# Banded attention in the mixing phase: softmax division moved into the probability transposes, and the output norm done feature-major in place of a transposed-back pass

A Trainium2 kernel in Tile, reviewed for correctness before it was run.

## The reference

~~~python
import jax, jax.numpy as jnp
from jax import lax
import numpy as np
D_MODEL = 1024
BATCH = 1
SEQ = 1024
DEPTH = 1
DEC_BATCH = 8
DEC_SEQ = 8
PAST_LEN = 4096
PAGE_SIZE = 128
N_HEADS = 8
N_KV_HEADS = 2
HEAD_DIM = 64
GQA_GROUP = N_HEADS // N_KV_HEADS
WINDOW = 128
ATTN_WIDTH = N_HEADS * HEAD_DIM
KV_WIDTH = N_KV_HEADS * HEAD_DIM
SCALE = HEAD_DIM ** -0.5
HG_HEADS = 4
HG_DK = 128
HG_DV = 128
HG_KEY_WIDTH = HG_HEADS * HG_DK
HG_WIDTH = HG_HEADS * HG_DV
HG_CHUNK = 64
MIX_WIDTH = ATTN_WIDTH + HG_WIDTH
IN_SPLITS = [ATTN_WIDTH, KV_WIDTH, KV_WIDTH, HG_KEY_WIDTH, HG_KEY_WIDTH, HG_WIDTH, HG_WIDTH]
IN_WIDTH = sum(IN_SPLITS)
D_FF = 2816
EPS = 1e-6
kernel_name = "hymba_swa_sink_hgrn2_macaron_step"
def rms_norm(x, g):
    xf = x.astype(jnp.float32)
    y = xf * lax.rsqrt(jnp.mean(xf * xf, axis=-1, keepdims=True) + EPS)
    return (y * g.astype(jnp.float32)).astype(x.dtype)
def swiglu(x, w_gu, w_down):
    g, u = jnp.split(x @ w_gu, 2, axis=-1)
    return (jax.nn.silu(g) * u) @ w_down
def sink_probs(s, mask, sink):
    s = jnp.where(mask, s, -jnp.inf)
    sk = sink.astype(jnp.float32)[..., None, None]
    m = jnp.maximum(jnp.max(s, axis=-1, keepdims=True), sk)
    p = jnp.exp(s - m)
    den = jnp.sum(p, axis=-1, keepdims=True) + jnp.exp(sk - m)
    return p / den
def banded_window_attention(q, k, v, sinks):
    B, L = q.shape[:2]
    W = WINDOW
    nb = L // W
    qb = q.reshape(B, nb, W, N_KV_HEADS, GQA_GROUP, HEAD_DIM).astype(jnp.float32)
    def with_prev(a):
        a = a.reshape(B, nb, W, N_KV_HEADS, HEAD_DIM).astype(jnp.float32)
        prev = jnp.pad(a, ((0, 0), (1, 0), (0, 0), (0, 0), (0, 0)))[:, :-1]
        return jnp.concatenate([prev, a], axis=2)
    kk, vv = with_prev(k), with_prev(v)
    s = jnp.einsum('bnqhgd,bnkhd->bnhgqk', qb, kk) * SCALE
    qi = jnp.arange(W)[:, None]
    kj = jnp.arange(2 * W)[None, :]
    dist = qi + W - kj
    band = (dist >= 0) & (dist <= WINDOW)
    valid = (jnp.arange(nb)[:, None, None] > 0) | (kj >= W)[None]
    mask = band[None] & valid
    p = sink_probs(s, mask[:, None, None], sinks.reshape(N_KV_HEADS, GQA_GROUP))
    out = jnp.einsum('bnhgqk,bnkhd->bnqhgd', p, vv)
    keep = min(WINDOW, L)
    return out.reshape(B, L, ATTN_WIDTH).astype(q.dtype), k[:, L - keep:], v[:, L - keep:]
def cached_window_attention(q, k, v, sinks, k_buf, v_buf):
    Bd, Ld = q.shape[:2]
    Wb = k_buf.shape[1]
    kk = jnp.concatenate([k_buf.astype(k.dtype), k], axis=1)
    vv = jnp.concatenate([v_buf.astype(v.dtype), v], axis=1)
    s = jnp.einsum('bqhgd,bkhd->bhgqk', q.astype(jnp.float32), kk.astype(jnp.float32)) * SCALE
    dist = (Wb + jnp.arange(Ld))[:, None] - jnp.arange(Wb + Ld)[None, :]
    mask = (dist >= 0) & (dist <= WINDOW)
    p = sink_probs(s, mask, sinks.reshape(N_KV_HEADS, GQA_GROUP))
    out = jnp.einsum('bhgqk,bkhd->bqhgd', p, vv.astype(jnp.float32))
    return out.reshape(Bd, Ld, ATTN_WIDTH).astype(q.dtype), kk[:, Ld:], vv[:, Ld:]
def hgrn2_chunked(q, k, logf, v, s0):
    B, L = q.shape[:2]
    C = min(HG_CHUNK, L)
    n = -(-L // C)
    pad = n * C - L
    def prep(a):
        a = jnp.pad(a, ((0, 0), (0, pad), (0, 0), (0, 0)))
        return a.reshape(B, n, C, a.shape[2], a.shape[3]).transpose(1, 0, 3, 2, 4)
    qc, kc, gc, vc = prep(q), prep(k), prep(logf), prep(v)
    causal = jnp.tril(jnp.ones((C, C), dtype=bool))[:, :, None]
    def step(S, inp):
        qb, kb, gb, vb = inp
        G = jnp.cumsum(gb, axis=2)
        diff = G[:, :, :, None, :] - G[:, :, None, :, :]
        decay = jnp.exp(jnp.where(causal, diff, -jnp.inf))
        A = jnp.einsum('bhtk,bhsk,bhtsk->bhts', qb, kb, decay)
        o = jnp.einsum('bhts,bhsv->bhtv', A, vb) + jnp.einsum('bhtk,bhkv->bhtv', qb * jnp.exp(G), S)
        G_last = G[:, :, -1:, :]
        S = jnp.exp(G_last[:, :, 0, :])[..., None] * S + jnp.einsum(
            'bhsk,bhsv->bhkv', kb * jnp.exp(G_last - G), vb)
        return S, o
    S, o = lax.scan(step, s0, (qc, kc, gc, vc))
    o = o.transpose(1, 0, 3, 2, 4).reshape(B, n * C, q.shape[2], v.shape[3])[:, :L]
    return o, S
def setup_inputs(seed: int = 0) -> dict:
    key = jax.random.key(seed)
    ks = jax.random.split(key, 24)
    f32 = jnp.float32
    win_buf = min(WINDOW, PAST_LEN)
    def nrm(k, shape, scale):
        return jax.random.normal(k, shape, f32) * scale
    def gain(k, shape):
        return 1.0 + 0.02 * jax.random.normal(k, shape, f32)
    return {
        "x_prompt": nrm(ks[0], (BATCH, SEQ, D_MODEL), 1.0),
        "x_sample": nrm(ks[1], (DEC_BATCH, DEC_SEQ, D_MODEL), 1.0),
        "cache_k_win": nrm(ks[2], (DEPTH, DEC_BATCH, win_buf, N_KV_HEADS, HEAD_DIM), 1.0),
        "cache_v_win": nrm(ks[3], (DEPTH, DEC_BATCH, win_buf, N_KV_HEADS, HEAD_DIM), 1.0),
        "state_hgrn": nrm(ks[4], (DEPTH, DEC_BATCH, HG_HEADS, HG_DK, HG_DV), 0.5),
        "w_in": nrm(ks[5], (DEPTH, D_MODEL, IN_WIDTH), D_MODEL ** -0.5),
        "b_in": nrm(ks[6], (DEPTH, IN_WIDTH), 0.02),
        "attn_sinks": nrm(ks[7], (DEPTH, N_HEADS), 0.5),
        "attn_out_norm": gain(ks[8], (DEPTH, ATTN_WIDTH)),
        "hg_lb_logits": nrm(ks[9], (DEPTH + 1, HG_KEY_WIDTH), 0.1),
        "hg_out_norm": gain(ks[10], (DEPTH, HG_DV)),
        "w_out": nrm(ks[11], (DEPTH, MIX_WIDTH, D_MODEL), MIX_WIDTH ** -0.5),
        "ffn1_w_gu": nrm(ks[12], (DEPTH, D_MODEL, 2 * D_FF), D_MODEL ** -0.5),
        "ffn1_w_down": nrm(ks[13], (DEPTH, D_FF, D_MODEL), D_FF ** -0.5),
        "ffn2_w_gu": nrm(ks[14], (DEPTH, D_MODEL, 2 * D_FF), D_MODEL ** -0.5),
        "ffn2_w_down": nrm(ks[15], (DEPTH, D_FF, D_MODEL), D_FF ** -0.5),
        "norm_ffn1_pre": gain(ks[16], (DEPTH, D_MODEL)),
        "norm_ffn1_post": gain(ks[17], (DEPTH, D_MODEL)),
        "norm_mix_pre": gain(ks[18], (DEPTH, D_MODEL)),
        "norm_mix_post": gain(ks[19], (DEPTH, D_MODEL)),
        "norm_ffn2_pre": gain(ks[20], (DEPTH, D_MODEL)),
        "norm_ffn2_post": gain(ks[21], (DEPTH, D_MODEL)),
    }
def reference(x_prompt, x_sample, cache_k_win, cache_v_win, state_hgrn,
              w_in, b_in, attn_sinks, attn_out_norm, hg_lb_logits, hg_out_norm, w_out,
              ffn1_w_gu, ffn1_w_down, ffn2_w_gu, ffn2_w_down,
              norm_ffn1_pre, norm_ffn1_post, norm_mix_pre, norm_mix_post,
              norm_ffn2_pre, norm_ffn2_post):
    f32 = jnp.float32
    lb_all = jnp.cumsum(jax.nn.softmax(hg_lb_logits.astype(f32), axis=0), axis=0)
    def run_layer(x, l, attend, s0):
        B, L = x.shape[:2]
        x = x + 0.5 * rms_norm(swiglu(rms_norm(x, norm_ffn1_pre[l]), ffn1_w_gu[l], ffn1_w_down[l]),
                               norm_ffn1_post[l])
        h = rms_norm(x, norm_mix_pre[l])
        z = h @ w_in[l] + b_in[l]
        q, k, v, hq, hf, hi, hg = jnp.split(z, [int(c) for c in np.cumsum(IN_SPLITS)[:-1]], axis=-1)
        q = q.reshape(B, L, N_KV_HEADS, GQA_GROUP, HEAD_DIM)
        k = k.reshape(B, L, N_KV_HEADS, HEAD_DIM)
        v = v.reshape(B, L, N_KV_HEADS, HEAD_DIM)
        a, k_new, v_new = attend(q, k, v, attn_sinks[l])
        a = rms_norm(a, attn_out_norm[l])
        lb = lb_all[l].reshape(HG_HEADS, HG_DK)
        hq = jax.nn.silu(hq.reshape(B, L, HG_HEADS, HG_DK).astype(f32))
        f = lb + (1.0 - lb) * jax.nn.sigmoid(hf.reshape(B, L, HG_HEADS, HG_DK).astype(f32))
        o, S = hgrn2_chunked(hq, 1.0 - f, jnp.log(f),
                             hi.reshape(B, L, HG_HEADS, HG_DV).astype(f32), s0)
        o = rms_norm(o, hg_out_norm[l]) * jax.nn.silu(hg.reshape(B, L, HG_HEADS, HG_DV).astype(f32))
        o = o.reshape(B, L, HG_WIDTH).astype(x.dtype)
        mix = jnp.concatenate([a, o], axis=-1) @ w_out[l]
        x = x + rms_norm(mix, norm_mix_post[l])
        x = x + 0.5 * rms_norm(swiglu(rms_norm(x, norm_ffn2_pre[l]), ffn2_w_gu[l], ffn2_w_down[l]),
                               norm_ffn2_post[l])
        return x, k_new, v_new, S
    yp, ys = x_prompt, x_sample
    kp, vp, sp, kd, vd, sd = [], [], [], [], [], []
    for l in range(DEPTH):
        s0p = jnp.zeros((x_prompt.shape[0], HG_HEADS, HG_DK, HG_DV), f32)
        yp, k1, v1, s1 = run_layer(yp, l, banded_window_attention, s0p)
        kp.append(k1); vp.append(v1); sp.append(s1)
        def attend_cached(q, k, v, sinks, l=l):
            return cached_window_attention(q, k, v, sinks, cache_k_win[l], cache_v_win[l])
        ys, k2, v2, s2 = run_layer(ys, l, attend_cached, state_hgrn[l].astype(f32))
        kd.append(k2); vd.append(v2); sd.append(s2)
    return (yp, ys, jnp.stack(kp), jnp.stack(vp), jnp.stack(sp), jnp.stack(kd), jnp.stack(vd), jnp.stack(sd))
_drawn_inputs = setup_inputs
def setup_inputs(seed=0):
    import zlib
    import numpy as np
    out = dict(_drawn_inputs(seed))
    spreads = {}
    factors = {'attn_sinks': 8.0,
     'attn_out_norm': 18.904,
     'hg_out_norm': 26.673,
     'norm_ffn1_pre': 3.224,
     'norm_ffn1_post': 4.64,
     'norm_mix_post': 11.33,
     'norm_ffn2_pre': 20.51,
     'norm_ffn2_post': 34.126}
    for name, (base, spread) in spreads.items():
        noise = np.random.default_rng([zlib.crc32(name.encode()), seed]).standard_normal(out[name].shape)
        drawn = base * np.exp(spread * noise) if base else spread * noise
        out[name] = __import__('jax').numpy.asarray(drawn.astype(out[name].dtype))
    for name, factor in factors.items():
        out[name] = (out[name] * factor).astype(out[name].dtype)
    return out
~~~

## The kernel before

This version passed the check below.

Parts that the change does not touch are left out, as marked.

~~~python
from contextlib import ExitStack, nullcontext
import concourse.bass as bass
import concourse.tile as tile
from concourse import mybir
from concourse._compat import with_exitstack
from concourse.masks import make_identity
F32 = mybir.dt.float32
F32R = mybir.dt.float32r
I32 = mybir.dt.int32
U8 = mybir.dt.uint8
BF16 = mybir.dt.bfloat16
AF = mybir.ActivationFunctionType
ALU = mybir.AluOpType
PSUM = bass.MemoryType.PSUM
DRAM = bass.MemoryType.DRAM
P = 128
D = 1024
KC = D // P
DFF = 2816
NJ = DFF // P
NK = NJ // 2
WIDTH = [320, 384, 384]
BLK0 = [0, 2, 5]
NPB = [2, 3, 3]
NS = 64
EPS = 1e-6
NEG = -1e30
RS = -(3 / 256) ** (1 / 15)
MAGIC = -553590190
C_F1POST, C_MPRE, C_MPOST, C_F2PRE, C_F2POST, C_BIN, C_LB, C_HGN, C_AON = (
    0, 8, 16, 24, 32, 40, 62, 70, 71)
NROWS = 75
Z_K, Z_V, Z_HQ, Z_HF, Z_HI, Z_HG = 4, 5, 6, 10, 14, 18
LEVELS = [64, 32, 16, 8, 4, 2, 1]
NRAW = 3
WARM = 12
PLACE = ((0, 0, 1), (1, 0, 0))
TURNS = ((0, 0), (0, 1)), ((0, 2), (1, 0)), ((1, 1), (1, 2))
P1 = 1.0
@with_exitstack
def tile_step(ctx: ExitStack, tc: tile.TileContext, A: dict, O: list):
    nc = tc.nc
    V, S, G, PE = nc.vector, nc.scalar, nc.gpsimd, nc.tensor
    cp = ctx.enter_context(tc.tile_pool(name="cp", bufs=1))
    pp = ctx.enter_context(tc.tile_pool(name="pp", bufs=1))
    ps = ctx.enter_context(tc.tile_pool(name="ps", bufs=1, space=PSUM))
    dr = ctx.enter_context(tc.tile_pool(name="dr", bufs=1, space=DRAM))
# ... lines 48 to 51 left out
    def mmbank(s="mm"):
        return ps.tile([P, 512], F32, tag="mm", bufs=4, name=uid(s))
    def axbank(s="ax"):
        return ps.tile([P, 512], F32, tag="ax", bufs=4, name=uid(s))
    def hslot(n):
        w = WIDTH[n]
        return pp.tile([P, 4, w], F32R, tag=f"h{w}", bufs=8 if w == 384 else 4, name=uid("h"))
    def big(dt=F32, shape=(P, 4, 384)):
        return pp.tile(list(shape), dt, tag="big", bufs=12, name=uid("big"))
# ... lines 61 to 71 left out
    def rawslot(shape=(P, KC, P)):
        return pp.tile(list(shape), F32, tag="raw", bufs=NRAW, name=uid("raw"))
# ... lines 74 to 76 left out
    def tick():
        for name in list(streams):
            st = streams[name]
            st[2] += st[1]
            while st[2] >= 1.0:
                st[2] -= 1.0
                if next(st[0], "end") == "end":
                    del streams[name]
                    break
    def need(name):
        st = streams.pop(name, None)
        if st is not None:
            for _ in st[0]:
                pass
    mhalf = cp.tile([P, 8], F32, name="mhalf")
    V.memset(mhalf, -0.5)
    ident = cp.tile([P, P], F32, name="ident")
    make_identity(nc, ident)
    ones = cp.tile([P, P], F32, name="ones")
    V.memset(ones, 1.0)
    junk = cp.tile([P, 512], BF16, name="junk")
    omean = cp.tile([P, P], F32, name="omean")
    V.memset(omean, 1.0 / D)
    S.activation(junk[:, :P], ones, AF.Silu)
    cols = cp.tile([P, NROWS], F32, name="cols")
    f1pre = cp.tile([P, KC], F32, name="f1pre")
    halfpost = cp.tile([P, 16], F32, name="halfpost")
    nsinkb = cp.tile([P, 8], F32, name="nsinkb")
    amask = cp.tile([P, 192], F32, name="amask")
    amask1 = cp.tile([P, P], F32, name="amask1")
    smask = cp.tile([P, 136], F32, name="smask")
    ssink = cp.tile([P, 2], F32, name="ssink")
    seqm = cp.tile([P, 4], F32, name="seqm")
    lmask = {h: cp.tile([P, 32], U8, name=f"lm{h}") for h in LEVELS[2:]}
    ident32 = cp.tile([P, 32], F32, name="ident32")
    lb = cp.tile([P, 4], F32, name="lb")
    omlb = cp.tile([P, 4], F32, name="omlb")
    def gains():
        nc.sync.dma_start(cols, A["cols"])
        V.tensor_scalar(halfpost[:, 0:8], cols[:, C_F1POST:C_F1POST + 8], 0.5, None, op0=ALU.mult)
        V.tensor_scalar(halfpost[:, 8:16], cols[:, C_F2POST:C_F2POST + 8], 0.5, None, op0=ALU.mult)
    def mix_consts():
        nc.sync.dma_start(nsinkb, A["attn_sinks"].partition_broadcast(P))
        V.tensor_scalar(nsinkb, nsinkb, -1.0, None, op0=ALU.mult)
        nc.sync.dma_start(ssink, A["sample_sinks"])
        band = tmp2("band", (P, 256))
        V.memset(band, 0.0)
        G.affine_select(band, band, pattern=[[1, 256]], compare_op=ALU.is_ge, fill=NEG,
                        base=0, channel_multiplier=-1)
        G.affine_select(band, band, pattern=[[-1, 256]], compare_op=ALU.is_ge, fill=NEG,
                        base=P, channel_multiplier=1)
        V.tensor_copy(amask[0:64], band[0:64, 0:192])
        V.tensor_copy(amask[64:P], band[64:P, 64:256])
        V.tensor_copy(amask1, amask[:, 64:192])
        V.memset(amask1[0:64, 0:64], NEG)
        tmp = pp.tile([P, 8, P], I32, tag="big", bufs=12, name="mtmp")
        tf = pp.tile([P, 8, P], F32, tag="big", bufs=12, name="mtmpf")
        col, row, x = tmp[:, 0], tmp[:, 1], tmp[:, 2]
        G.iota(col, pattern=[[1, P]], base=0, channel_multiplier=0)
        G.iota(row, pattern=[[0, P]], base=0, channel_multiplier=1)
        s5 = tmp[:, 3, 0:32]
        V.tensor_scalar(s5, row[:, 0:32], 31, None, op0=ALU.bitwise_and)
# ... lines 139 to 152 left out
        tm2 = pp.tile([P, 4, 136], I32, tag="big", bufs=12, name="mtmp2")
        tf2 = pp.tile([P, 4, 136], F32, tag="big", bufs=12, name="mtmpf2")
# ... lines 155 to 163 left out
        e = cp.tile([P, 3, 4], F32, name="lbe")
# ... lines 165 to 190 left out
    def small():
        return pp.tile([P, 4, 8], F32, tag="small", bufs=10, name=uid("sm"))
# ... lines 193 to 196 left out
    def load_w(src, pool, tag, bufs, shape=(P, KC, P)):
        raw = rawslot(shape)
        nc.sync.dma_start(raw, src)
        hi = pool.tile(list(shape), F32R, tag=tag, bufs=bufs, name=uid(tag + "h"))
        lo = pool.tile(list(shape), F32R, tag=tag, bufs=bufs, name=uid(tag + "l"))
# ... lines 202 to 223 left out
    def rows_of(n, i):
        return min(P, WIDTH[n] - i * P)
    def new_h(n):
        return [[hslot(n), hslot(n)], [hslot(n), hslot(n)]]
    def tmp2(name, shape=(P, 512)):
        return pp.tile(list(shape), F32, tag="t2", bufs=8, name=uid(name))
    def mean_root(ss, dst=None):
        w = ss.shape[-1]
        bank = axbank("rb")
        y = tmp2("rt")[:, :w]
        x = bank[:, :w]
        made = PE.matmul(x, omean, ss, start=True, stop=True)
        t = tmp2("mt")[:, :w]
        V.tensor_scalar(y.bitcast(I32), x.bitcast(I32), -0.5, float(MAGIC), op0=ALU.mult, op1=ALU.add)
        S.activation(t, y, AF.Square)
        V.tensor_tensor(t, x, t, op=ALU.mult)
        V.scalar_tensor_tensor(y, t, -3.0 * RS ** 2, y, op0=ALU.add, op1=ALU.mult)
        S.activation(t, y, AF.Square)
        V.tensor_tensor(t, x, t, op=ALU.mult)
        q = tmp2("mq")[:, :w]
        V.scalar_tensor_tensor(q, t, -40.0 / 3 * RS ** 6, t, op0=ALU.add, op1=ALU.mult)
        end = V.scalar_tensor_tensor(x if dst is None else dst, q, 80.0 * RS ** 12, y, op0=ALU.add, op1=ALU.mult)
        return made, x, end
    def sum_squares(E, ss, sq, d):
        if d == 1:
            return V.scalar_tensor_tensor(ss, ss, EPS * D / P, sq, op0=ALU.add, op1=ALU.add)
        return E.tensor_tensor(ss, ss, sq, op=ALU.add)
    def bcast_steps(part, w, out, add=None):
        ss = tmp2("ss")
        for d in range(KC):
            if d == 0:
                S.activation(ss[:, :w], part(d), AF.Square)
                continue
            sq = tmp2("sq")
            S.activation(sq[:, :w], part(d), AF.Square)
            sum_squares(G if add else V, ss[:, :w], sq[:, :w], d)
            if d % 3 == 0 or add:
                yield
        yield
        if add:
            yield
            yield
        rb = mean_root(ss[:, :w])[1]
        yield
        yield
        out.append(rb)
        yield
    def post_t(y, xsrc, gpost, xdst=None):
# ... lines 272 to 274 left out
        rb = []
        yield from bcast_steps(part, w, rb)
        for d in range(KC):
            xt = tmp2("xt")
# ... lines 279 to 287 left out
    def pre_t(y, gpre, h):
# ... lines 289 to 294 left out
        for d in range(KC):
# ... lines 296 to 300 left out
            if d % 2:
                yield
    def row_rms(n, y, blocks, sm, dst=None):
        b0, b1 = blocks[0], blocks[-1] + 1
        if rows_of(n, b1 - 1) < P:
# ... lines 306 to 317 left out
        rsqrt(sm[:, 1, b0:b1], sm[:, 0, b0:b1], (sm[:, 2, b0:b1], sm[:, 3, b0:b1]))
    def gain_row(ap, scale, hf):
        g = tmp2("gb")
        nc.scalar.dma_start(g, ap[0:1, hf * 512:hf * 512 + 512].partition_broadcast(P))
        if scale is not None:
            V.tensor_scalar(g, g, scale, None, op0=ALU.mult)
        return g
    def half_n(y, hf, sm, gpost, scale):
        for i in range(3):
            S.activation(junk, y[hf][:, i], AF.Square, scale=D ** -0.5,
# ... lines 328 to 333 left out
    def post_n(n, y, sm, xsrc, xdst=None):
# ... lines 335 to 342 left out
        for i in range(3):
# ... lines 344 to 351 left out
            yield
    def pre_n(n, y, gpre, h, dst):
        w = WIDTH[n]
        sm = small()
# ... lines 356 to 390 left out
    def pre_x(n, y, gpre, part, SF):
# ... lines 392 to 402 left out
        if n == 2:
            yield from sums_s(part, SF)
    def pre_s(n, y, gpre, part, SF, dst=None):
        sm = small()
        row_rms(n, y, [0, 1, 2], sm, dst)
# ... lines 408 to 447 left out
    x1T = dr.tile([P, KC, WIDTH[0]], F32, name="x1T")
    x2T = dr.tile([P, KC, WIDTH[0]], F32, name="x2T")
    x1N = [dr.tile([384, D], F32, name=f"x1N{n}") for n in range(2)]
    x2N = [dr.tile([384, D], F32, name=f"x2N{n}") for n in range(2)]
# ... lines 452 to 480 left out
    def pre_first(x, gpre, h, raws, wts):
# ... lines 482 to 495 left out
        def weight(n, k, m, e="V"):
            if k == 0:
                tiles[n] = [pp.tile([P, KC, P], F32R, tag="wsp", bufs=8, name=uid("w")) for _ in range(2)]
# ... lines 499 to 562 left out
    CHAIN = {1: ("X", True, False), 6: ("X", False, False), 7: ("X", False, False), 4: ("X", False, True),
# ... lines 564 to 566 left out
    def make_ffn(wgu, wdn, h, tag):
        f = FFN()
        f.SF, f.ys, f.pool, f.root = {}, {}, None, None
        acts = dr.tile([P, NJ, WIDTH[0]], F32, name=f"act{tag}")
        FA = dr.tile([P, NK, 7, 384], F32, name=f"fa{tag}")
        FB = dr.tile([P, NK, 4, 512], F32, name=f"fb{tag}")
        FH = dr.tile([P, NK, 2, 512], F32, name=f"fh{tag}")
# ... lines 574 to 616 left out
        def factor(u, m):
# ... lines 618 to 635 left out
            if m in (1, 2, 3, 8):
                w = pp.tile([P, 2, 512], F32R, tag="wsp", bufs=8, name=uid("w"))
            else:
                w = f.pool.tile([P, 2, 512], F32R, tag="wf", bufs=4, name=uid("w"))
# ... lines 640 to 705 left out
        def in_place(m, k, t):
            if m in halves:
                hi = pp.tile([P, 512], F32R, tag="t2", bufs=8, name=uid("fh"))
# ... lines 709 to 723 left out
        AHEAD = 4
# ... lines 725 to 764 left out
        W, AC = {}, {}
        def kept_tile(i):
            return big(F32R) if i > 7 else hslot(1)
        def begin_down():
            W[0] = Ahead([lambda k=k, hf=hf: load_w(wdn[k * 256:(k + 1) * 256, hf * 512:hf * 512 + 512].rearrange(
                "(k p) m -> p k m", p=P), pp, "wsp", 8, (P, 2, 512)) for hf in range(2) for k in range(NK)])
            def act(k):
                t = kept_tile(k).rearrange("p (k l) w -> p k l w", k=2)[:, :, :, :WIDTH[0]]
                raw = f.pool.tile([P, 2, WIDTH[0]], F32, tag="wf", bufs=4, name=uid("ar"))
# ... lines 774 to 804 left out
        SLOT = {1: 0, 5: 1, 6: 2, 2: 3, 7: 4, 4: 5, 3: 6}
        GROUPS = [range(k, min(k + 2, NK)) for k in range(0, NK, 2)]
        def begin_pair(ms, inner):
            def weight(m, ks):
                n, k0 = len(ks), ks[0]
                if m in halves:
                    hi, lo = [pp.tile([P, 2, 512], F32R, tag="wsp", bufs=8, name=uid("w")) for _ in range(2)]
# ... lines 812 to 821 left out
                hi, lo = [pp.tile([P, 2, 512], F32R, tag="wsp", bufs=8, name=uid("w")) for _ in range(2)]
                split(hi[:, :n], lo[:, :n], raw[:, :n])
                return hi, lo
            def act(m, ks):
                n, k0 = len(ks), ks[0]
                t = hslot(1).rearrange("p (k l) w -> p k l w", k=2)
                if inner:
                    raw = f.pool.tile([P, 2, 384], F32, tag="wf", bufs=4, name=uid("ar"))
                else:
                    raw = pp.tile([P, 2, 384], F32, tag="h384", bufs=8, name=uid("ar"))
# ... lines 832 to 838 left out
        def put(m, i, bank):
# ... lines 840 to 857 left out
            else:
                add(y2[0])
        def pair(ms, inner=True, each=None, last=None, late=1):
            if ms not in W:
                begin_pair(ms, inner)
            for m in ms:
# ... lines 864 to 868 left out
                for gs in [GROUPS[g:g + 1] for g in range(cut)] + [GROUPS[cut:]]:
# ... lines 870 to 873 left out
                    for i, bank in enumerate(banks):
                        ts = slice(i * P, (i + 1) * P)
                        for g, ks in enumerate(gs):
                            if i == 0:
                                ops.append((W[ms].next(), AC[ms].next()))
                            wt, a = ops[g]
                            for k2, k in enumerate(ks):
                                with tc.issue_after(behind) if behind else nullcontext():
                                    mm = mm3(bank, (a[:, k2, 1, ts], a[:, k2, 0, ts]), (wt[0][:, k2], wt[1][:, k2]),
                                             k == 0, k == NK - 1)
                        behind = mm if end and each is not None and m == ms[-1] else None
                        if end:
                            put(m, i, bank)
                            if m == ms[-1] and each is not None:
                                each(i)
                    for _ in gs:
                        tick()
                        tick()
            W.pop(ms), AC.pop(ms)
        def head(js):
            wts = loads0(js)
# ... lines 895 to 899 left out
        f.begin_pair, f.pair, f.gated0 = begin_pair, pair, gated0
        return f
    def mixing(tp, h):
        w_in, w_out = A["w_in"], A["w_out"][0]
        def t2(shape=(P, 512)):
            return tmp2("t2", shape)
        aon = tp.tile([P, 512], F32, tag="aon", name="aon")
        nc.sync.dma_start(aon, A["attn_out_norm"][0:1].partition_broadcast(P))
        bhi = tp.tile([P, 512], F32, tag="bhi", name="bhi")
        nc.sync.dma_start(bhi, A["b_in"][0:1, 1792:2304].partition_broadcast(P))
        own = tp.tile([P, 4, 32], BF16, tag="own", name="own")
        of = tmp2("own", (P, 4, 32))
        G.memset(of, 1.0)
        G.affine_select(of, of, pattern=[[-8, 4], [1, 32]], compare_op=ALU.is_ge, fill=0.0, base=0,
                        channel_multiplier=0)
        G.affine_select(of, of, pattern=[[8, 4], [-1, 32]], compare_op=ALU.is_ge, fill=0.0, base=7,
                        channel_multiplier=0)
        G.tensor_copy(own, of)
        Z, KX, VN, MT, M = {}, {}, {}, {}, {}
        state = [None]
        def bias(c):
            return cols[:, C_BIN + c:C_BIN + c + 1]
        def col_tile(c):
            return load_up(w_in, c * P)
        def w_in_units(n):
            w = WIDTH[n]
            npb = NPB[n]
            z = Z[n] = {}
            def tr(c, dst):
                wt = col_tile(c)
                bank = mmbank()
                proj(bank[:, :w], wt, h[n], w, range(4))
                tick()
                proj(bank[:, :w], wt, h[n], w, range(4, 8))
                V.tensor_scalar(dst, bank[:, :w], bias(c), None, op0=ALU.add)
                tick()
            kx = KX[n] = tp.tile([P, 512], F32, tag="kx", bufs=2, name=uid("kx"))
            vn = VN[n] = tp.tile([P, 4, P], F32, tag="vn", bufs=2, name=uid("vn"))
# ... lines 938 to 974 left out
            if n == 0:
                both_parts = []
                for kh in range(2):
                    t = pp.tile([P, 4, 2, NS], F32R, tag="t2", bufs=8, name=uid("hs"))
# ... lines 979 to 994 left out
            if n == 0:
                t = t2()
                S.copy(t[:NS], banks[2][NS:])
                G.tensor_tensor(t[:NS], t[:NS], bhi[:NS], op=ALU.add)
# ... lines 999 to 1004 left out
            S.activation(z["g"][:, :, :w], z["g"][:, :, :w], AF.Silu)
            V.tensor_scalar(z["g"][:, :, :w], z["g"][:, :, :w], cols[:, C_HGN:C_HGN + 1], None, op0=ALU.mult)
        def put_mix(n, half, sl, src):
            hi, lo = MT[n][0][half], MT[n][1][half]
            S.copy(hi[:, :, sl], src)
            V.tensor_tensor(lo[:, :, sl], src, hi[:, :, sl].bitcast(F32), op=ALU.subtract)
        def finish_attn(n, o, r, sl):
            sm = small()
            S.activation(junk[:r], o[:r], AF.Square, accum_out=sm[:r, 0, 0:1])
            V.tensor_scalar(sm[:r, 0, 0:1], sm[:r, 0, 0:1], 1.0 / 512, EPS, op0=ALU.mult, op1=ALU.add)
            rsqrt(sm[:r, 1, 0:1], sm[:r, 0, 0:1], (sm[:r, 2, 0:1], sm[:r, 3, 0:1]))
            V.scalar_tensor_tensor(o[:r], o[:r], sm[:r, 1, 0:1], aon[:r], op0=ALU.mult, op1=ALU.mult)
            yield
            yield
            yield
            b4 = axbank("oT").rearrange("p (c t) -> p c t", c=4)
            for c in range(4):
                PE.transpose(b4[:, c, :r], o[:r, c * P:(c + 1) * P], ident[:r, :r])
            put_mix(n, 0, sl, b4[:, :, :r])
            yield
        def attn_block(n, b):
            zq, kx, vn = Z[n]["q"], KX[n], VN[n]
            first = n == 0 and b == 0
            sm, mx = small(), small()
            of_ = t2()
            halves = (0, 1)
            cs = slice(64 if first else 0, 192)
            mask = amask1 if first else amask
            pieces = [t for t in ((0, 0), (0, 1), (1, 1), (1, 0), (0, 2), (1, 2)) if not first or sum(t) > 1]
            def of(x, pr):
                return x.rearrange("p (g r i) -> p g r i", g=2, r=2)[:, :, pr]
            def rows(par):
                return slice(64 * par, 64 * par + 64)
            for pr in range(2):
                pt, banks = [], [axbank("sc")[:, :384].rearrange("p (i c) -> p i c", i=2) for _ in range(2)]
                for i in range(2):
                    for hq in halves:
                        k0 = b * P + 64 * hq
                        for g in range(2):
                            PE.matmul(banks[g][rows(hq), i, cs],
                                      zq[rows(g), 2 * pr + i, b * P + 64 * hq:b * P + 64 * hq + 64],
                                      kx[rows(g), k0 + cs.start:k0 + cs.stop], start=True, stop=True)
                for g in range(2):
                    pt.append(t2())
                    p = pt[g][:, 64:448].rearrange("p (i c) -> p i c", i=2)
                    G.memset(pt[g][rows(0), 448:], 0.0)
                    G.memset(pt[g][rows(1), :64], 0.0)
                    for i in range(2):
                        hd = 4 * g + 2 * pr + i
                        V.tensor_tensor_reduce(out=p[:, i, cs], in0=banks[g][:, i, cs], in1=mask,
                                               op0=ALU.add, op1=ALU.max, scale=1.0, scalar=NEG,
                                               accum_out=mx[:, 0, hd:hd + 1])
                V.scalar_tensor_tensor(of(sm[:, 1], pr), of(mx[:, 0], pr), -0.125, of(nsinkb, pr),
                                       op0=ALU.mult, op1=ALU.min)
                for g in range(2):
                    for i in range(2):
                        hd = 4 * g + 2 * pr + i
                        S.activation(pt[g][:, 64 + 192 * i + cs.start:256 + 192 * i],
                                     pt[g][:, 64 + 192 * i + cs.start:256 + 192 * i], AF.Exp, bias=sm[:, 1, hd:hd + 1],
                                     scale=0.125, accum_out=mx[:, 1, hd:hd + 1])
                V.tensor_tensor(of(sm[:, 2], pr), of(sm[:, 1], pr), of(nsinkb, pr), op=ALU.subtract)
                S.activation(of(sm[:, 2], pr), of(sm[:, 2], pr), AF.Exp)
                yield
                yield
                pT, tb2 = [], [axbank("pT").rearrange("p (g i s q) -> p g i s q", g=2, i=2, s=2) for _ in range(2)]
                for i in range(2):
                    for g in range(2):
                        for slot, at in ((0, (0, 64)), (1, (128, -64))):
                            for hq in halves:
                                if not first or slot != hq:
                                    c = 64 + 192 * i + at[hq]
                                    PE.transpose(tb2[hq][:, g, i, slot], pt[g][rows(hq), c:c + P],
                                                 ident[rows(hq), rows(hq)])
                for hq in halves:
                    t = t2((P, 2, 2, 2, 64))
                    ss = slice(1 - hq, 2 - hq) if first else slice(0, 2)
                    (S.copy if hq else V.tensor_copy)(t[:, :, :, ss], tb2[hq][:, :, :, ss])
                    pT.append(t)
                yield
                ob = [axbank("pv")[:, :256].rearrange("p (i h q) -> p i h q", i=2, h=2) for _ in range(2)]
                for turn in TURNS:
                    for g in range(2):
                        for par, (hq, blk) in enumerate(turn):
                            if (hq, blk) in pieces:
                                alone = (hq, blk) in ((0, 1), (1, 1))
                                PE.matmul(ob[par][rows(g), :, hq], vn[rows(par), b + (blk + hq) // 2, rows(g)],
                                          pT[hq][rows(par), g, :, PLACE[hq][blk]],
                                          start=alone or first or blk == 0, stop=alone or blk == 2)
                src = of_[:, pr * 256:pr * 256 + 256].rearrange("p (i h q) -> p i h q", i=2, h=2)
                if first:
                    S.copy(src[:, :, 0], ob[0][:, :, 0])
                    V.tensor_copy(src[:, :, 1], ob[0][:, :, 1])
                    V.tensor_tensor(src[:, :, 1], ob[1][:, :, 1], src[:, :, 1], op=ALU.add)
                else:
                    S.copy(src, ob[0])
                    V.tensor_tensor(src, ob[1], src, op=ALU.add)
                if pr:
                    yield
            V.tensor_tensor(mx[:, 2], mx[:, 1], sm[:, 2], op=ALU.add)
            V.reciprocal(mx[:, 3], mx[:, 2])
            yield
            tb = axbank("pvT")
            for m in range(4):
                PE.transpose(tb[:, m * P:(m + 1) * P], of_[:, m * P:(m + 1) * P], ident)
            o = t2()
            V.tensor_tensor(o.rearrange("p (g m d) -> p m g d", g=2, m=4),
                            tb.rearrange("p (m g d) -> p m g d", m=4, g=2),
                            mx[:, 3].rearrange("p (g m) -> p m g", g=2).unsqueeze(3).to_broadcast([P, 4, 2, 64]),
                            op=ALU.mult)
            yield from finish_attn(n, o, P, slice(b * P, (b + 1) * P))
        def intra(n, res):
            z, w, pw = Z[n], WIDTH[n], NPB[n] * P
            K, Q, f = [z[i] for i in ("k", "hq", "f")]
            pool_d = big()
            D = pool_d.rearrange("p a t -> p (a t)")
            At = big(F32, (P, 3, 4, P))
            G.memset(At, 0.0)
            C = tp.tile([P, 3, 4, 32], F32, tag="cm", bufs=1, name=uid("cm"))
# ... lines 1123 to 1129 left out
            def parts(h):
                return [(P, slice(0, 3))] if n else [(P, slice(0, 2))] + ([(NS, slice(2, 3))] if h <= 4 else [])
            def blocks(s, h):
                b5 = axbank(s)[:, :384].rearrange("p (b a t) -> p b a t", b=3, a=4)
                for r, bs in parts(h):
                    for b in range(bs.start, bs.stop):
                        for a in range(4):
                            for i in range(r // 32):
                                cs = slice(b * P + 32 * i, b * P + 32 * i + 32)
                                PE.matmul(b5[32 * i:32 * i + 32, b, a], K[:, a, cs], Q[:, a, cs],
                                          start=True, stop=True)
                return b5
            b5 = blocks("ld", 1)
            for r, bs in parts(1):
                V.tensor_tensor(C[:r, bs], b5[:r, bs], ident32[:r].unsqueeze(1).unsqueeze(1).to_broadcast(
                    [r, bs.stop - bs.start, 4, 32]), op=ALU.mult)
            V.tensor_tensor(Q[:, :, :w], Q[:, :, :w], f[:, :, :w], op=ALU.mult)
# ... lines 1147 to 1232 left out
        def hgrn_block(n, b):
# ... lines 1234 to 1236 left out
            if first:
                state[0] = tp.tile([P, 4, P], F32, tag="st", name="st")
# ... lines 1239 to 1266 left out
        def sample_attn():
# ... lines 1268 to 1273 left out
            vsc = dr.tile([NS, P], F32, name="vsc")
# ... lines 1275 to 1288 left out
            osc = dr.tile([4, P, 64], F32, name="osc")
            for hb in range(2):
                vc = cached("cache_v_win", hb)
                for g in range(2):
# ... lines 1293 to 1305 left out
                    S.activation(sm[:, 0, 2:3], sm[:, 0, 2:3], AF.Exp)
                    S.activation(p, p, AF.Exp, bias=sm[:, 0, 3:4], scale=0.125, accum_out=sm[:, 1, 0:1])
                    V.tensor_tensor(sm[:, 1, 1:2], sm[:, 1, 0:1], sm[:, 0, 2:3], op=ALU.add)
                    V.reciprocal(sm[:, 1, 2:3], sm[:, 1, 1:2])
                    yield
                    bank = axbank("spT")
                    PE.transpose(bank[:, :P], p[:, :P], ident)
                    PE.transpose(bank[:8, P:2 * P], p[:, P:136], ident)
                    pT = t2((P, 2, P))
                    V.tensor_copy(pT[:, 0], bank[:, :P])
                    V.tensor_copy(pT[:8, 1], bank[:8, P:2 * P])
                    yield
                    ob = axbank("spv")
                    for i in range(4):
                        PE.matmul(ob[32 * i:32 * i + 32, :64], pT[:, 0, 32 * i:32 * i + 32],
                                  vc[:, i, g * 64:g * 64 + 64], start=True, stop=False, skip_group_check=True)
                    for i in range(4):
                        c = i * P + g * 64
                        PE.matmul(ob[32 * i:32 * i + 32, :64], pT[:8, 1, 32 * i:32 * i + 32],
                                  vnb[hb][:8, c:c + 64], start=False, stop=True, skip_group_check=True)
                    o = t2((P, 64))
                    V.tensor_scalar(o, ob[:, :64], sm[:, 1, 2:3], None, op0=ALU.mult)
                    nc.sync.dma_start(osc[2 * g + hb], o)
                    yield
            o = t2()
            for b in range(8):
                for g in range(2):
                    nc.sync.dma_start(
                        o[8 * b:8 * b + 8, 256 * g:256 * g + 256].rearrange("t (m d) -> t m d", m=4),
                        osc[2 * g + b // 4, 32 * (b % 4):32 * (b % 4) + 32].rearrange("(m t) d -> t m d", m=4))
            yield
            yield from finish_attn(n, o, NS, slice(256, 320))
        def sample_hgrn():
            n, c0, r = 0, 256, NS
            z = Z[n]
            At, Q, K, D = [M[n][i] for i in ("At", "Q", "K", "D8")]
            At, Q, K, D = At[:, 2], Q[:, :, c0:c0 + r], K[:, :, c0:c0 + r], D[:, :, c0 // 8:(c0 + r) // 8]
            def parts(shape):
                return [pp.tile(list(shape), F32R, tag="t2", bufs=8, name=uid("sp")) for _ in range(2)]
            ks = t2((P, 4, r))
            S.copy(ks, K)
            tb = axbank("skT")[:, :256].rearrange("p (f t) -> p f t", f=2)
            for f in range(2):
                PE.transpose(tb[:, f], ks[:, 2 * f:2 * f + 2].rearrange("p e t -> p (e t)"), ident)
            kt = pp.tile([P, 2, 2, P], F32R, tag="t2", bufs=8, name=uid("sp"))
            kn = kt[:, 0], kt[:, 1]
            split(*kn, tb)
            ob = axbank("sav")
            sr = [slice(32 * hf, 32 * hf + 32) for hf in range(4)]
            for f in range(2):
                sts = []
                qm2 = t2((P, 2, 2, 4, 32))
                qms = [qm2[:, e] for e in range(2)]
                for a in (2 * f, 2 * f + 1):
                    st = big(F32, (P, 8, P))
                    nc.sync.dma_start(st, A["state_hgrn"][0][:, a].rearrange("b k v -> k b v"))
                    G.tensor_tensor(qms[a % 2], Q[:, a].rearrange("p (f t) -> p f t", f=2).unsqueeze(2).to_broadcast(
                        [P, 2, 4, 32]), own.unsqueeze(1).to_broadcast([P, 2, 4, 32]), op=ALU.mult)
                    sts.append(st)
                vb = t2((P, 4, P))
                for rs, c in ((slice(0, NS), 256 * f), (slice(NS, P), P * f)):
                    V.tensor_tensor(vb[rs], z["v"][rs, 2, c:c + P].unsqueeze(1).to_broadcast([NS, 4, P]),
# ... lines 1368 to 1471 left out
    RM = [0.88, 1.08, 1.24]
    RA0, RA1, RB0, RB1 = 1.2, 0.75, 0.6, 0.8
    HEAD1, HEAD2 = 9, (4, 13, 22)
    PA, PB, PC = (1, 6, 2), (5, 3), (7, 4)
# ... lines 1476 to 1478 left out
    XAT = first[3], first[4]
# ... lines 1480 to 1509 left out
    with tc.tile_pool(name="f1", bufs=1) as tp:
# ... lines 1511 to 1538 left out
    with tc.tile_pool(name="mx", bufs=1) as tp:
# ... lines 1540 to 1603 left out
    with tc.tile_pool(name="f2", bufs=1) as tp:
        f2.pool = tp
        f2.head(range(HEAD2[1] + 1, HEAD2[2]))
        f2.begin(units(NK))
        need("c2")
        f2.up({NJ - 1: f2.begin_down})
        f2.down(last=lambda: f2.begin_pair(PA, True))
        stream("c0", out0(), 1.5)
        f2.pair(PA, last=lambda: f2.begin_pair(PB, True))
        f2.pair(PB, last=lambda: f2.begin_pair((7,), True))
        y, sm = f2.ys[1], small()
        stream("c1", seq(*[half_n(y, hf, sm, A["norm_ffn2_post"], 0.5) for hf in range(2)],
                         post_n(1, y, sm, x2N[0], O[0][0:384])), 1.5)
        f2.pair((7,), last=lambda: f2.begin_pair((4,), True))
        stream("half", ready_half(), 0.5)
        f2.pair((4,), True, each, last2, late=4)
_OUTS = [(768, 1024), (128, 8, 320), (128, 128), (128, 128), (1, 1, 4, 128, 128),
         (8, 120, 128), (8, 120, 128), (1, 8, 4, 128, 128), (128, 64), (64, 128)]
def _laid_out(inputs):
    import numpy as np
    a = {k: np.asarray(v) for k, v in inputs.items()}
    def columns(x):
        return x.reshape(-1, P).T
    def feature_major(x):
        return x.T.reshape(KC, P, -1).transpose(1, 0, 2).reshape(P, -1)
    def tiles(w):
        return w.reshape(KC, P, -1, P).transpose(2, 1, 0, 3).reshape(-1, P, KC * P)
    xp, w_in, b = a["x_prompt"][0], a["w_in"][0], a["b_in"][0]
    heads = [h * 64 + d for m in range(4) for h in (m, m + 4) for d in range(64)]
    paired = np.array(heads + list(range(512, 2816)))
    out = {k: a[k] for k in ("cache_k_win", "cache_v_win", "state_hgrn", "b_in", "attn_sinks", "attn_out_norm", "w_out",
                             "ffn1_w_down",
                             "ffn2_w_down", "norm_ffn1_post", "norm_mix_post", "norm_ffn2_post")}
    out.update(
        x0T=feature_major(np.concatenate([xp[:256], a["x_sample"].reshape(NS, D)])),
        xT=np.stack([feature_major(xp[256:640]), feature_major(xp[640:1024])]),
        x_rest=xp[256:],
        ffn1_w_gu=tiles(a["ffn1_w_gu"][0]), ffn2_w_gu=tiles(a["ffn2_w_gu"][0]), w_in=tiles(w_in[:, paired]),
        w_val=w_in[:, 1792:2304].reshape(4, 2, P, 512).transpose(0, 2, 1, 3).reshape(4, P, 1024),
        norm_ffn1_pre=columns(a["norm_ffn1_pre"]),
        cols=np.concatenate([columns(x) for x in (
            a["norm_ffn1_post"], a["norm_mix_pre"], a["norm_mix_post"], a["norm_ffn2_pre"], a["norm_ffn2_post"],
            b[paired], a["hg_lb_logits"], a["hg_out_norm"], a["attn_out_norm"])], axis=1),
        sample_sinks=np.tile(np.repeat(a["attn_sinks"].reshape(2, 4).T, 8, axis=0), (4, 1)),
        cache_kT=a["cache_k_win"][0].reshape(8, P, P).transpose(2, 0, 1).reshape(P, 8 * P))
    return {k: np.ascontiguousarray(v) for k, v in out.items()}
def _returned(o):
    import numpy as np
    y0 = o[1].transpose(2, 1, 0).reshape(320, D)
    heads = (2, 64)
    return (np.concatenate([y0[:256], o[0]])[None], y0[256:].reshape(8, 8, D),
            o[2].T.reshape(1, 1, P, *heads), o[3].reshape(1, 1, P, *heads), o[4],
            np.concatenate([o[5], o[8].T.reshape(8, 8, P)], axis=1).reshape(1, 8, P, *heads),
            np.concatenate([o[6], o[9].reshape(8, 8, P)], axis=1).reshape(1, 8, P, *heads), o[7])
def kernel(**inputs):
    import numpy as _np
    import concourse.bacc as _bacc
    from concourse.bass_utils import run_bass_kernel_spmd as _run
    nc = _bacc.Bacc("TRN2", target_bir_lowering=False, num_devices=1, dynamic_dma_scratch_size=1024)
    arrays, A, O = {}, {}, []
    for name, a in _laid_out(inputs).items():
        arrays[f"in_{name}_dram"] = a
        A[name] = nc.dram_tensor(f"in_{name}_dram", a.shape, mybir.dt.from_np(a.dtype), kind="ExternalInput").ap()
    for i, shape in enumerate(_OUTS):
        O.append(nc.dram_tensor(f"out_{i}_dram", shape, F32, kind="ExternalOutput").ap())
    with tile.TileContext(nc, schedule_with_timeline_sim=True) as tc:
        tile_step(tc, A, O)
    r = _run(nc, [arrays], core_ids=[0])
    return _returned([_np.asarray(r.results[0][f"out_{i}_dram"]) for i in range(len(_OUTS))])
~~~

## The change

Each prompt block's attention used to be transposed to token rows, divided by the softmax denominator, normalised, and transposed back. The change multiplies the unnormalised probabilities by a diagonal matrix of reciprocal denominators during the transpose that already exists, so the attention output arrives normalised and feature-major. The RMS statistic then comes from squares, one all-ones matmul and the shared Newton routine, and the gain becomes a per-partition scale. The rows of `w_out` and the gain columns are permuted on the host to the paired head order, and the sample path writes that same order.

~~~diff
--- before.py
+++ after.py
@@ -108,8 +108,9 @@
     ssink = cp.tile([P, 2], F32, name="ssink")
     seqm = cp.tile([P, 4], F32, name="seqm")
     lmask = {h: cp.tile([P, 32], U8, name=f"lm{h}") for h in LEVELS[2:]}
     ident32 = cp.tile([P, 32], F32, name="ident32")
+    ident64 = cp.tile([P, 64], F32, name="ident64")
     lb = cp.tile([P, 4], F32, name="lb")
     omlb = cp.tile([P, 4], F32, name="omlb")
     def gains():
         nc.sync.dma_start(cols, A["cols"])
@@ -128,8 +129,9 @@
         V.tensor_copy(amask[0:64], band[0:64, 0:192])
         V.tensor_copy(amask[64:P], band[64:P, 64:256])
         V.tensor_copy(amask1, amask[:, 64:192])
         V.memset(amask1[0:64, 0:64], NEG)
+        V.tensor_tensor(ident64, ident[:, 0:64], ident[:, 64:P], op=ALU.add)
         tmp = pp.tile([P, 8, P], I32, tag="big", bufs=12, name="mtmp")
         tf = pp.tile([P, 8, P], F32, tag="big", bufs=12, name="mtmpf")
         col, row, x = tmp[:, 0], tmp[:, 1], tmp[:, 2]
         G.iota(col, pattern=[[1, P]], base=0, channel_multiplier=0)
@@ -226,24 +228,25 @@
     def new_h(n):
         return [[hslot(n), hslot(n)], [hslot(n), hslot(n)]]
     def tmp2(name, shape=(P, 512)):
         return pp.tile(list(shape), F32, tag="t2", bufs=8, name=uid(name))
+    def newton(y, x, t, q, dst):
+        V.tensor_scalar(y.bitcast(I32), x.bitcast(I32), -0.5, float(MAGIC), op0=ALU.mult, op1=ALU.add)
+        S.activation(t, y, AF.Square)
+        V.tensor_tensor(t, x, t, op=ALU.mult)
+        V.scalar_tensor_tensor(y, t, -3.0 * RS ** 2, y, op0=ALU.add, op1=ALU.mult)
+        S.activation(t, y, AF.Square)
+        V.tensor_tensor(t, x, t, op=ALU.mult)
+        q = q() if callable(q) else q
+        V.scalar_tensor_tensor(q, t, -40.0 / 3 * RS ** 6, t, op0=ALU.add, op1=ALU.mult)
+        return V.scalar_tensor_tensor(dst, q, 80.0 * RS ** 12, y, op0=ALU.add, op1=ALU.mult)
     def mean_root(ss, dst=None):
         w = ss.shape[-1]
         bank = axbank("rb")
         y = tmp2("rt")[:, :w]
         x = bank[:, :w]
         made = PE.matmul(x, omean, ss, start=True, stop=True)
-        t = tmp2("mt")[:, :w]
-        V.tensor_scalar(y.bitcast(I32), x.bitcast(I32), -0.5, float(MAGIC), op0=ALU.mult, op1=ALU.add)
-        S.activation(t, y, AF.Square)
-        V.tensor_tensor(t, x, t, op=ALU.mult)
-        V.scalar_tensor_tensor(y, t, -3.0 * RS ** 2, y, op0=ALU.add, op1=ALU.mult)
-        S.activation(t, y, AF.Square)
-        V.tensor_tensor(t, x, t, op=ALU.mult)
-        q = tmp2("mq")[:, :w]
-        V.scalar_tensor_tensor(q, t, -40.0 / 3 * RS ** 6, t, op0=ALU.add, op1=ALU.mult)
-        end = V.scalar_tensor_tensor(x if dst is None else dst, q, 80.0 * RS ** 12, y, op0=ALU.add, op1=ALU.mult)
+        end = newton(y, x, tmp2("mt")[:, :w], lambda: tmp2("mq")[:, :w], x if dst is None else dst)
         return made, x, end
     def sum_squares(E, ss, sq, d):
         if d == 1:
             return V.scalar_tensor_tensor(ss, ss, EPS * D / P, sq, op0=ALU.add, op1=ALU.add)
@@ -902,10 +905,9 @@
     def mixing(tp, h):
         w_in, w_out = A["w_in"], A["w_out"][0]
         def t2(shape=(P, 512)):
             return tmp2("t2", shape)
-        aon = tp.tile([P, 512], F32, tag="aon", name="aon")
-        nc.sync.dma_start(aon, A["attn_out_norm"][0:1].partition_broadcast(P))
+        dg = tp.tile([P, 512], F32, tag="dg", name="dg")
         bhi = tp.tile([P, 512], F32, tag="bhi", name="bhi")
         nc.sync.dma_start(bhi, A["b_in"][0:1, 1792:2304].partition_broadcast(P))
         own = tp.tile([P, 4, 32], BF16, tag="own", name="own")
         of = tmp2("own", (P, 4, 32))
@@ -1007,27 +1009,51 @@
         def put_mix(n, half, sl, src):
             hi, lo = MT[n][0][half], MT[n][1][half]
             S.copy(hi[:, :, sl], src)
             V.tensor_tensor(lo[:, :, sl], src, hi[:, :, sl].bitcast(F32), op=ALU.subtract)
+        def gain(c):
+            return cols[:, C_AON + c:C_AON + c + 1]
         def finish_attn(n, o, r, sl):
             sm = small()
             S.activation(junk[:r], o[:r], AF.Square, accum_out=sm[:r, 0, 0:1])
             V.tensor_scalar(sm[:r, 0, 0:1], sm[:r, 0, 0:1], 1.0 / 512, EPS, op0=ALU.mult, op1=ALU.add)
             rsqrt(sm[:r, 1, 0:1], sm[:r, 0, 0:1], (sm[:r, 2, 0:1], sm[:r, 3, 0:1]))
-            V.scalar_tensor_tensor(o[:r], o[:r], sm[:r, 1, 0:1], aon[:r], op0=ALU.mult, op1=ALU.mult)
+            V.tensor_scalar(o[:r], o[:r], sm[:r, 1, 0:1], None, op0=ALU.mult)
             yield
             yield
             yield
             b4 = axbank("oT").rearrange("p (c t) -> p c t", c=4)
             for c in range(4):
                 PE.transpose(b4[:, c, :r], o[:r, c * P:(c + 1) * P], ident[:r, :r])
-            put_mix(n, 0, sl, b4[:, :, :r])
+            t = t2((P, 4, r))
+            for c in range(4):
+                S.activation(t[:, c], b4[:, c, :r], AF.Copy, scale=gain(c))
+            put_mix(n, 0, sl, t)
+            yield
+        def finish_block(n, o, sl):
+            o = o.rearrange("p (m q) -> p m q", m=4)
+            y, t, ss, q = [dg[:, i * P:(i + 1) * P] for i in range(4)]
+            V.tensor_tensor(dg[:, :256], dg[:, :256], dg[:, 256:], op=ALU.add)
+            V.scalar_tensor_tensor(ss, y, EPS / P, t, op0=ALU.add, op1=ALU.add)
+            for m in range(4):
+                S.activation(o[:, m], o[:, m], AF.Copy, scale=gain(m))
+            yield
+            yield
+            x = axbank("ms")[:, :P]
+            PE.matmul(x, ones, ss, start=True, stop=True)
+            newton(y, x, t, q, ss)
+            yield
+            yield
+            yield
+            V.tensor_tensor(o, o, ss.unsqueeze(1).to_broadcast([P, 4, P]), op=ALU.mult)
+            put_mix(n, 0, sl, o)
             yield
         def attn_block(n, b):
             zq, kx, vn = Z[n]["q"], KX[n], VN[n]
             first = n == 0 and b == 0
             sm, mx = small(), small()
             of_ = t2()
+            dgs = dg.rearrange("p (r g i q) -> p r g i q", r=2, g=2, i=2)
             halves = (0, 1)
             cs = slice(64 if first else 0, 192)
             mask = amask1 if first else amask
             pieces = [t for t in ((0, 0), (0, 1), (1, 1), (1, 0), (0, 2), (1, 2)) if not first or sum(t) > 1]
@@ -1063,8 +1089,12 @@
                                      pt[g][:, 64 + 192 * i + cs.start:256 + 192 * i], AF.Exp, bias=sm[:, 1, hd:hd + 1],
                                      scale=0.125, accum_out=mx[:, 1, hd:hd + 1])
                 V.tensor_tensor(of(sm[:, 2], pr), of(sm[:, 1], pr), of(nsinkb, pr), op=ALU.subtract)
                 S.activation(of(sm[:, 2], pr), of(sm[:, 2], pr), AF.Exp)
+                V.tensor_tensor(of(mx[:, 2], pr), of(mx[:, 1], pr), of(sm[:, 2], pr), op=ALU.add)
+                V.reciprocal(of(mx[:, 3], pr), of(mx[:, 2], pr))
+                V.tensor_tensor(dgs[:, pr], ident64.unsqueeze(1).unsqueeze(1).to_broadcast([P, 2, 2, 64]),
+                                of(mx[:, 3], pr).unsqueeze(3).to_broadcast([P, 2, 2, 64]), op=ALU.mult)
                 yield
                 yield
                 pT, tb2 = [], [axbank("pT").rearrange("p (g i s q) -> p g i s q", g=2, i=2, s=2) for _ in range(2)]
                 for i in range(2):
@@ -1072,10 +1102,10 @@
                         for slot, at in ((0, (0, 64)), (1, (128, -64))):
                             for hq in halves:
                                 if not first or slot != hq:
                                     c = 64 + 192 * i + at[hq]
-                                    PE.transpose(tb2[hq][:, g, i, slot], pt[g][rows(hq), c:c + P],
-                                                 ident[rows(hq), rows(hq)])
+                                    PE.matmul(tb2[hq][:, g, i, slot], pt[g][rows(hq), c:c + P],
+                                              dgs[rows(hq), pr, g, i], start=True, stop=True)
                 for hq in halves:
                     t = t2((P, 2, 2, 2, 64))
                     ss = slice(1 - hq, 2 - hq) if first else slice(0, 2)
                     (S.copy if hq else V.tensor_copy)(t[:, :, :, ss], tb2[hq][:, :, :, ss])
@@ -1097,22 +1127,11 @@
                     V.tensor_tensor(src[:, :, 1], ob[1][:, :, 1], src[:, :, 1], op=ALU.add)
                 else:
                     S.copy(src, ob[0])
                     V.tensor_tensor(src, ob[1], src, op=ALU.add)
-                if pr:
-                    yield
-            V.tensor_tensor(mx[:, 2], mx[:, 1], sm[:, 2], op=ALU.add)
-            V.reciprocal(mx[:, 3], mx[:, 2])
-            yield
-            tb = axbank("pvT")
-            for m in range(4):
-                PE.transpose(tb[:, m * P:(m + 1) * P], of_[:, m * P:(m + 1) * P], ident)
-            o = t2()
-            V.tensor_tensor(o.rearrange("p (g m d) -> p m g d", g=2, m=4),
-                            tb.rearrange("p (m g d) -> p m g d", m=4, g=2),
-                            mx[:, 3].rearrange("p (g m) -> p m g", g=2).unsqueeze(3).to_broadcast([P, 4, 2, 64]),
-                            op=ALU.mult)
-            yield from finish_attn(n, o, P, slice(b * P, (b + 1) * P))
+                S.activation(dg[:, pr * 256:pr * 256 + 256], of_[:, pr * 256:pr * 256 + 256], AF.Square,
+                             scale=512.0 ** -0.5)
+            yield from finish_block(n, of_, slice(b * P, (b + 1) * P))
         def intra(n, res):
             z, w, pw = Z[n], WIDTH[n], NPB[n] * P
             K, Q, f = [z[i] for i in ("k", "hq", "f")]
             pool_d = big()
@@ -1330,9 +1349,9 @@
             o = t2()
             for b in range(8):
                 for g in range(2):
                     nc.sync.dma_start(
-                        o[8 * b:8 * b + 8, 256 * g:256 * g + 256].rearrange("t (m d) -> t m d", m=4),
+                        o[8 * b:8 * b + 8].rearrange("t (m g d) -> t g m d", m=4, g=2)[:, g],
                         osc[2 * g + b // 4, 32 * (b % 4):32 * (b % 4) + 32].rearrange("(m t) d -> t m d", m=4))
             yield
             yield from finish_attn(n, o, NS, slice(256, 320))
         def sample_hgrn():
@@ -1630,21 +1649,23 @@
         return w.reshape(KC, P, -1, P).transpose(2, 1, 0, 3).reshape(-1, P, KC * P)
     xp, w_in, b = a["x_prompt"][0], a["w_in"][0], a["b_in"][0]
     heads = [h * 64 + d for m in range(4) for h in (m, m + 4) for d in range(64)]
     paired = np.array(heads + list(range(512, 2816)))
-    out = {k: a[k] for k in ("cache_k_win", "cache_v_win", "state_hgrn", "b_in", "attn_sinks", "attn_out_norm", "w_out",
+    w_out = a["w_out"][0]
+    out = {k: a[k] for k in ("cache_k_win", "cache_v_win", "state_hgrn", "b_in", "attn_sinks",
                              "ffn1_w_down",
                              "ffn2_w_down", "norm_ffn1_post", "norm_mix_post", "norm_ffn2_post")}
     out.update(
         x0T=feature_major(np.concatenate([xp[:256], a["x_sample"].reshape(NS, D)])),
         xT=np.stack([feature_major(xp[256:640]), feature_major(xp[640:1024])]),
         x_rest=xp[256:],
         ffn1_w_gu=tiles(a["ffn1_w_gu"][0]), ffn2_w_gu=tiles(a["ffn2_w_gu"][0]), w_in=tiles(w_in[:, paired]),
         w_val=w_in[:, 1792:2304].reshape(4, 2, P, 512).transpose(0, 2, 1, 3).reshape(4, P, 1024),
+        w_out=np.concatenate([w_out[heads], w_out[512:]])[None],
         norm_ffn1_pre=columns(a["norm_ffn1_pre"]),
         cols=np.concatenate([columns(x) for x in (
             a["norm_ffn1_post"], a["norm_mix_pre"], a["norm_mix_post"], a["norm_ffn2_pre"], a["norm_ffn2_post"],
-            b[paired], a["hg_lb_logits"], a["hg_out_norm"], a["attn_out_norm"])], axis=1),
+            b[paired], a["hg_lb_logits"], a["hg_out_norm"], a["attn_out_norm"][:, heads])], axis=1),
         sample_sinks=np.tile(np.repeat(a["attn_sinks"].reshape(2, 4).T, 8, axis=0), (4, 1)),
         cache_kT=a["cache_k_win"][0].reshape(8, P, P).transpose(2, 0, 1).reshape(P, 8 * P))
     return {k: np.ascontiguousarray(v) for k, v in out.items()}
 def _returned(o):
~~~

## The check

The check is the build for the chip, then a run in the instruction-level simulator with its race detector on. The run must end, and the outputs must be finite and agree with the reference within bounds. The ways it can end:

A. it passes
B. a data race: two accesses to the same memory (SBUF, PSUM or DRAM) that nothing orders, a PSUM bank conflict among them
C. a semaphore race: a wait that different increments can meet, or an increment or clear that is not ordered with a wait and can change what the wait sees
D. deadlock or hang: instructions wait on each other for ever, whether the build finds the cycle, the simulator stops, or the run times out
E. NaN or inf turns up in an output or on the way
F. wrong values: finite, but they differ from the reference by more than the check allows
G. a read of memory that was never written or still holds another tile's data, or an access out of bounds
H. the build refuses the kernel: no space, an operand or instruction that the hardware rules do not allow, or a check of the builder such as low-precision accumulation
I. the chip stops the program with an error

## The review, before the run

**Diagonal matmul.** `ident64 = ident[:, 0:64] + ident[:, 64:P]` has a one where row % 64 == q. `dgs[:, pr]` holds it times `mx[:, 3]`, indexed (g, i), which is the order `of(x, pr)` gives for hd = 4g + 2pr + i. `PE.matmul(tb2[hq][:, g, i, slot], pt[g][rows(hq), c:c + P], dgs[rows(hq), pr, g, i])` therefore gives out[j, q] = pt[64hq+q, c+j] / den. Both operands start at partition 0 or 64, K is 64, and the output is [128, 64]. Every matmul is a whole group (start and stop). The two row tiles write different banks, because `tb2` is split by `hq`.

**Denominator.** `mx[:, 1]` and `sm[:, 2]` for this `pr` are written above the new add, so the reciprocal sees complete values.

**Unwritten columns in the first block.** For i=0, hq=0, slot 1, c is 192, so columns 192:320 are read while 256:320 were not written. The old transpose read the same bytes. A bad column j reaches only output row j. Those are rows 64–127 of that slot, and the PV piece (0,2) uses rows 0–63. The exposure does not grow.

**The shared `dg` tile.** There is one buffer with three uses per block.
- Half `pr` holds diagonals, read by PE, and is then overwritten by `S.activation(dg[:, pr * 256:...], ..., AF.Square)`. Tile orders that write-after-read.
- `finish_block` reads all 512 columns, all written by the two Squares.
- y, t, ss and q are disjoint quarters. `ss` is read by the matmul before `newton` overwrites it.

Block b+1 writes `dg` only after `yield from finish_block` ends, provided blocks run one after another in a stream. The stream setup is not shown; two attention blocks interleaved would corrupt values.

**Norm arithmetic.** Square with scale 512^-0.5 gives x²/512. The add folds m0+m2 and m1+m3, then `EPS / P` is added per partition and `ones` sums 128 partitions. The result is mean + EPS. `newton` is the old body of `mean_root` unchanged, with `q` still allocated lazily there. The gain is applied after the squares are taken.

**Head order.** `of_` is [g·64+d, m·128+t]. `heads` runs m, then (m, m+4), then d, so chunk m, partition g·64+d matches `w_out[heads]` and `attn_out_norm[:, heads]`. The sample DMA view `"t (m g d) -> t g m d"` fills the same columns, and `gain(c)` follows its transpose.

**Slots.** `of_` lives longer, but the old second tile `o` and the `pvT` bank are gone. The new `t` in `finish_attn` comes after the last read of `o`, with no yield before its release. A block still yields 12 times. `ms` is used and finished without a yield. No new pressure appears on `t2` (8) or `ax` (4).

**Operands.** `newton` has one PSUM input per VectorE instruction, which respects the limit in the Trainium skill's "PSUM — Partial Sum Buffer". The broadcast multiply has three free dimensions, like existing code. A per-partition scale on an activation is allowed by "ScalarE: Activation LUTs".

**SBUF space.** `dg` replaces `aon` byte for byte. `ident64` adds 256 B per partition for the whole kernel. Visible `pp` tags total about 206,080 B, `cp` about 5,340 B, and `wf` 16,384 B, near 227,800 B. With 224 KiB less a 1 KiB scratch, about 228,200 B, about 400 B was free before hidden tiles. It should fit, narrowly.

**Least trust:** the SBUF margin under `ident64`, then the assumption that only one attention block uses `dg` at a time.

Chances: A 83%, B 1%, C 0.5%, D 2%, E 1%, F 5%, G 2%, H 5%, I 0.5%.

Forecast: A

## The result

The version read memory that it had not written, or went out of bounds.

~~~text
RuntimeError: Attempt to read data for sbuf tensor t2_1066_7324 (id: 941) accessed memory that's potentially conflicting with
  - ht_888_6202 (line 231, id: 791)
~~~

## The repair

A later version passed the same check. Against the failing version:

~~~diff
--- before.py
+++ after.py
@@ -1069,18 +1069,20 @@
                         for g in range(2):
                             PE.matmul(banks[g][rows(hq), i, cs],
                                       zq[rows(g), 2 * pr + i, b * P + 64 * hq:b * P + 64 * hq + 64],
                                       kx[rows(g), k0 + cs.start:k0 + cs.stop], start=True, stop=True)
                 for g in range(2):
                     pt.append(t2())
                     p = pt[g][:, 64:448].rearrange("p (i c) -> p i c", i=2)
                     G.memset(pt[g][rows(0), 448:], 0.0)
                     G.memset(pt[g][rows(1), :64], 0.0)
+                    if first:
+                        G.memset(pt[g][rows(0), 256:320], 0.0)
                     for i in range(2):
                         hd = 4 * g + 2 * pr + i
                         V.tensor_tensor_reduce(out=p[:, i, cs], in0=banks[g][:, i, cs], in1=mask,
                                                op0=ALU.add, op1=ALU.max, scale=1.0, scalar=NEG,
                                                accum_out=mx[:, 0, hd:hd + 1])
                 V.scalar_tensor_tensor(of(sm[:, 1], pr), of(mx[:, 0], pr), -0.125, of(nsinkb, pr),
                                        op0=ALU.mult, op1=ALU.min)
                 for g in range(2):
                     for i in range(2):
~~~

## Why

**The fault.** In the first prompt block, `first` is true and `cs` is 64:192. The score tile `pt[g]` is seen through `pt[g][:, 64:448].rearrange("p (i c) -> p i c", i=2)`. The `tensor_tensor_reduce` into `p[:, i, cs]` therefore writes columns 128:256 for i=0 and 320:448 for i=1, and the Exp stays inside those ranges. The two memsets add 448:512 on rows 0–63 and 0:64 on rows 64–127. On rows 0–63, nothing writes 256:320.

The new matmul takes `pt[g][rows(hq), c:c + P]` with `c = 64 + 192 * i + at[hq]`. The test `slot != hq` leaves two cases:

- slot 0, hq=1 gives c = 128 and 320 on rows 64–127. Columns 128:256 and 320:448 are all written.
- slot 1, hq=0 gives c = 192 and 384 on rows 0–63. Columns 384:512 are written. Columns 192:320 include the unwritten 256:320.

In later blocks `cs` is 0:192, so i=1 fills 256:448 and the gap closes.

**The message.** The read tile is named `t2_...`, the prefix `t2()` gives, and `pt` comes from `t2()`. The earlier tile is `ht_888_6202 (line 231...`. By the diff's hunk numbers, line 231 is the `pp.tile` in `tmp2`, tag "t2", bufs=8. Both tiles share the rotating slots, so the unwritten bytes still belonged to the earlier tile, and the simulator refuses such a read.

**The repair.** For the first block only, `G.memset(pt[g][rows(0), 256:320], 0.0)` writes exactly the missing rectangle. It overlaps neither 128:256 nor 320:448, so it alters no score. It is the only change between the failing and the passing version, so the run decides that this was the place. The read becomes a read of the tile's own bytes, so the cause of the refusal is removed. No wanted value changes, because the rectangle never reached one.

The stale columns become output rows 64–127 of slot 1 in `tb2[0]`. The only first-block piece that uses that slot is (0, 2). It stands first in its turn, so `par` is 0 and it takes rows 0–63.

The `dg` reuse, `finish_block`, `newton`, `ident64` and the host permutations are unchanged in the passing version, so none of them had to be mended.

**What is not settled.** The version before read the same bytes through `PE.transpose` and passed. The message shows only that the new version is refused. Perhaps this simulator treats a transpose's data read differently, or perhaps the slot history differed. With eight slots shared by many earlier tiles the first looks likelier, but no run separates the two. Nor does the message say which `pr` or `g` was hit first; all four score tiles of the block have the gap.

## On a chip

Probably only the checker objects. By the Trainium skill's "TensorE: Matmul & The Clock Gate" a matmul is `lhsT.T @ rhs`, so a stale stationary column reaches only its own output row, and the code shows that rows 64–127 of that slot are copied but never read by the PV matmuls. No chip run is shown.

## The review in hindsight

The review found the exact bytes: "For i=0, hq=0, slot 1, c is 192, so columns 192:320 are read while 256:320 were not written." It then dismissed them with "The old transpose read the same bytes" and "The exposure does not grow", and left G at 2%.

Two things were assumed there. The first is that the earlier pass covered this read. That pass covered a `PE.transpose`, and the diff replaces exactly that call with `PE.matmul` on the same slice, so the read belonged to an instruction that no run shown had tested.

The second is that an unused result makes the read acceptable. The argument that a bad column j reaches only output row j was right and settles the values. But the simulator refuses the read itself, whether or not the result is used. The tile also comes from the eight `t2` slots, so unwritten columns very likely hold another tile's data. The column count already made, with no write to 256:320 on rows 0–63, was reason to give G far more than 2%, even though the earlier pass spoke against it.

## What to carry to other kernels

When an instruction is swapped for another over the same slice, compare every byte it reads with every byte its tile has had written, and do so separately for the first trip, where ranges may be narrower. A pass by the old instruction does not vouch for the new one. That the result is discarded clears the numbers but not a checker that judges the read. In a rotating slot, fill the gap or narrow the slice; if the slice is narrowed, check every later read of the output rows that are then no longer written, such as the copy out of PSUM here.
